# A change to a kernel

A Trainium2 kernel in raw Bass. Each change is traced through the code before it is run; then its result is given, and at the end why.

## The inputs

From the reference program:

~~~python
D_MODEL = 1024
BATCH = 1
SEQ = 256
DEPTH = 2
GRID_W = 64
CTX_LEN = 256
QBLK = 128
ROPE_THETA = 10000.0
EPS = 1e-6
POOL_GROUPS = 4
POOL_CH = 64
POOL_DIM = POOL_GROUPS * POOL_CH
POOL_WINDOWS = (2, 4, 8, 16)
HEAD_DIM = 64
GQA_HEADS = 12
GQA_KV_HEADS = 4
GQA_GROUP = GQA_HEADS // GQA_KV_HEADS
GQA_Q_DIM = GQA_HEADS * HEAD_DIM
GQA_KV_DIM = GQA_KV_HEADS * HEAD_DIM
L0_IN = POOL_DIM + GQA_Q_DIM + 2 * GQA_KV_DIM
L0_MIX = POOL_DIM + GQA_Q_DIM
MLA_HEADS = 8
MLA_NOPE = 64
MLA_ROPE = 32
MLA_QK = MLA_NOPE + MLA_ROPE
MLA_V = 64
MLA_Q_LORA = 384
MLA_KV_LORA = 256
NA_HEADS = 8
NA_HEAD_DIM = 64
NA_DIM = NA_HEADS * NA_HEAD_DIM
NA_ROWS = 8
NA_COLS = 16
L1_IN = MLA_Q_LORA + MLA_KV_LORA + MLA_ROPE + 3 * NA_DIM
L1_MIX = MLA_HEADS * MLA_V + NA_DIM
FFN_DIM = -(-8 * D_MODEL // (3 * 256)) * 256
D_MIX = D_MODEL
GLA_HEADS = 4
GLA_DK = 64
GLA_DV = 128
GLA_QK = GLA_HEADS * GLA_DK
GLA_WIDTH = GLA_HEADS * GLA_DV
GLA_LOWRANK = 16
GLA_TAU = 16.0
GLA_CHUNK = 64
def setup_inputs(seed=0):
    out = dict(first_inputs(seed))
    for name, value in second_inputs(seed + 1).items():
        if name != "x":
            out[name + "_2"] = value
    return out
def setup_inputs(seed=0):
    import zlib
    import numpy as np
    out = dict(_drawn_inputs(seed))
    spreads = {}
    factors = {'l0_norm_mix': 2.675,
     'l0_pool_scale': 2.695,
     'l0_q_gain': 8.0,
     'l0_k_gain': 8.0,
     'l1_norm_mix': 7.551,
     'l1_mla_q_a_gain': 8.0,
     'l1_mla_kv_a_gain': 6.71,
     'l1_mla_q_gain': 8.0,
     'l1_mla_k_gain': 8.0,
     'l1_na_q_gain': 8.0,
     'l1_na_k_gain': 8.0,
     'l1_na_rpb': 8.0,
     'norm1_w_2': 4.784,
     'gla_a_b_2': 4.927,
     'gla_norm_w_2': 8.0,
     'conv_b_2': 30.759,
     'ssd_norm_w_2': 31.259,
     'norm2_w_2': 3.755,
     'final_norm_w_2': 8.113,
     'd_skip_2': 8.0}
    for name, (base, spread) in spreads.items():
        noise = np.random.default_rng([zlib.crc32(name.encode()), seed]).standard_normal(out[name].shape)
        drawn = base * np.exp(spread * noise) if base else spread * noise
        out[name] = jnp.asarray(drawn.astype(out[name].dtype))
    for name, factor in factors.items():
        out[name] = (out[name] * factor).astype(out[name].dtype)
    return out
~~~

## The kernel

This version passes the check below. Parts that the changes do not touch are left out, as marked.

~~~python
# ... lines 1 to 3 stand in the diff
from concourse import mybir
F32 = mybir.dt.float32
BF16 = mybir.dt.bfloat16
I32 = mybir.dt.int32
ALU = mybir.AluOpType
ACT = mybir.ActivationFunctionType
AX = mybir.AxisListType
D, T, PB = 1024, 256, 128
KD = D // PB
EPS = 1e-6
WC = 384
SLOT, SLOTS = KD * WC, 4
PART = 2 * D
HD = 64
GRID_W, NA_COLS, NA_ROWS = 64, 16, 8
NEG = -1.0e30
CQ, NQ, CKV, KR, NK, NV, L1N = 0, 384, 896, 1152, 1184, 1696, 2208
GQ, GK, GV, GG, GA, SZ, SDT, L2N, CONV = 0, 256, 512, 1024, 1536, 1552, 2064, 2072, 768
F0, F2, NE = 2816, 3584, 8
ROWS = {
    0: dict(qk=(0, 1024), pool=(1024, 256)),
    1: dict(qk=(0, 1024), mq=(1024, 768), mk=(1792, 768)),
    2: dict(ab=(0, 256), gn=(256, 128), sn=(384, 512), dtb=(896, 8), alog=(904, 8), dskip=(912, 8),
            fin=(1024, 1024)),
}
ROWW = 2560
COLS, _at = {}, 0
for _n, _w in (("cond", KD * 3), ("ada_b", 4 * 48), ("n_mix", 4 * KD), ("n_ffn", 4 * KD), ("qa", 3),
               ("kva", 2), ("conv_w", 2 * 24), ("conv_b", 2 * 6), ("router", KD * NE)):
    COLS[_n] = (_at, _w)
# ... lines 34 to 39 stand in the diff
class Signal:
    def __init__(self, nc, ctx, name):
        self.sem = ctx.enter_context(nc.semaphore(name))
        self.base = 0
    def at(self, n):
        return self.base + n
    def done(self, n):
        self.base += n
# ... lines 48 to 51 left out
        self.ready = sig("ready")
        self.turned = sig("turned")
        self.evacuated = sig("evacuated")
        self.made = sig("made")
# ... lines 56 to 68 left out
        self.hop_a = sig("hop_a")
        self.hop_b = sig("hop_b")
        self.hop_c = sig("hop_c")
# ... lines 72 to 80 left out
        self.ada_out = sig("ada_out")
        self.gate_made = sig("gate_row_made")
        self.gate_kept = sig("gate_row_kept")
        self.ht_kept = sig("turned_kept")
class Chain:
    def __init__(self, nc, ctx, name):
        self.sem = ctx.enter_context(nc.semaphore(name))
# ... lines 88 to 93 left out
    ctx = ExitStack()
    with ctx:
        build(nc, ctx, d, out)
def build(nc, ctx, d, out):
    def sb(name, shape, dt=F32):
        return ctx.enter_context(nc.sbuf_tensor(name, shape, dt))
    X, XC = sb("x_sb", [PB, 2, D]), sb("ctx_sb", [PB, 2, D])
    XN = sb("normed_or_mix", [PB, 4, D])
    HT = sb("turned", [PB, KD, 512])
    P = sb("projected", [PB, 4 * L1N])
    RING = sb("weights", [PB, SLOTS, SLOT])
    AUX = sb("aux", [PB, 4096])
# ... lines 106 to 109 left out
    ADA = sb("modulations", [PB, 4, 48, 3])
    MA = sb("mod_scale", [PB, 2, KD])
# ... lines 112 to 114 left out
    SQT = sb("square_consts", [PB, len(SQ), PB])
    MKG = sb("gla_mask", [PB, PB], I32)
    ROPE = sb("rope_tables", [PB, 2, 2, 48])
    COUNT = sb("most_tokens", [1, 2], I32)
    SM = sb("small", [PB, 256])
    Z16 = sb("zeros_bf16", [PB, 512], BF16)
    PS = ctx.enter_context(nc.psum_tensor("ps", [PB, 8, 512], F32))
    ident, tri, trig, blkg, negm, ones, iota, fold = (SQT[:, i, :] for i in range(len(SQ)))
    def col(name, i=0, n=1):
        a = COLS[name][0] + i
        return COL[:, a:a + n]
    def row(kind, name):
        a, w = ROWS[kind][name]
        return ROW[:, a:a + w]
    def sig(name):
        return Signal(nc, ctx, name)
    dve_step, act_step = Chain(nc, ctx, "dve_step"), Chain(nc, ctx, "act_step")
    first_in, const_in, x_in, rows_in, out_sem = sig("first_in"), sig("const_in"), sig("x_in"), sig("rows_in"), sig("out_sent")
# ... lines 133 to 137 left out
    expert_kept, expert_out = sig("expert_kept"), sig("expert_out")
    S = Signals(sig)
    plan = []
    def planned(name, n, first=0):
# ... lines 142 to 152 stand in the diff
    planned("l1_ukv", 3)
    planned("ada", 7, 34)
# ... lines 155 to 157 left out
    for layer in range(2):
# ... lines 159 to 162 left out
    place = Place()
# ... lines 164 to 167 left out
    def load_back(sp, src, n):
# ... lines 169 to 172 left out
        else:
            sp.sem_inc(back_in[s].sem, 16)
# ... lines 175 to 218 left out
    def release(eng):
        eng.sem_inc(front_used.sem, 1)
        eng.sem_inc(back_used.sem, 1)
    with nc.Block() as block:
        @block.sync
        def _(sp):
            sp.dma_start(COL[:, :], d["cols"]).then_inc(first_in.sem, 16)
            sp.dma_start(SQT[:, :, :], d["squares"]).then_inc(first_in.sem, 16)
            for n in range(SLOTS):
                load_front(sp, d["ada"][n], n)
                load_back(sp, d["ada"][n], n)
            sp.wait_ge(first_in.sem, 32)
        @block.scalar
        def _(act):
            act.wait_ge(first_in.sem, 32)
            act.wait_ge(cond_cleared.sem, 1)
            act_step(act, act.activation(CS[:, :, 0:3], col("cond", 0, 3 * KD).rearrange("p (a b) -> p a b", b=3),
                                         ACT.Silu))
        @block.vector
        def _(dve):
            dve.memset(CS[:, :, :], 0.0).then_inc(cond_cleared.sem, 1)
            dve_step(dve, dve.memset(Z16[:, :], 0.0))
            dve_step(dve, dve.memset(SM[:, :], 0.0))
            dve_step(dve, dve.memset(SM[:, 0:1], EPS))
            dve_step(dve, dve.memset(SM[:, 1:2], 1.0))
    EPSC, ONEC = SM[:, 0:1], SM[:, 1:2]
    per = WC // PB
    adar = KT[:, :, 0:WC]
# ... lines 247 to 253 stand in the diff
            if i >= 2:
                pe.wait_ge(S.ada_kept.sem, S.ada_kept.at(i - 1))
# ... lines 256 to 261 left out
            mm.then_inc(S.ada_rows.sem, 1)
        rows(0)
# ... lines 264 to 269 stand in the diff
            for m in range(per):
# ... lines 271 to 292 stand in the diff
            s.done(n)
    def feed_batch(block, n):
# ... lines 295 to 325 stand in the diff
                mm = pe.matmul(PS[:, 2 * g + k // 4, k % 4 * PB:(k % 4 + 1) * PB],
                               ADA[:, layer, part * KD + k, c:c + 1].broadcast_to([PB, PB]), ident,
                               start=True, stop=True)
            mm.then_inc(S.gate_made.sem, 1)
    def keep_gate(act, g, gates):
# ... lines 331 to 386 stand in the diff
                        in1=norm, op0=ALU.add, op1=ALU.mult))
                for k in range(KD):
# ... lines 389 to 401 stand in the diff
        S.hop_a.done(1)
        S.hop_b.done(1)
        if rows is not None:
            rows_in.done(16)
    def turn(src, tiles, nb, dst, scale=None):
        with nc.Block() as block:
            @block.tensor
            def _(pe):
                for k in range(tiles):
                    for b in range(nb):
                        t = pe.transpose(PS[:, k, b * PB:(b + 1) * PB], src(b)[:, k * PB:(k + 1) * PB], ident)
                    t.then_inc(S.turned.sem, 1)
            @block.vector
            def _(dve):
                for k in range(tiles):
                    dve.wait_ge(S.turned.sem, S.turned.at(k + 1))
                    if scale is None:
                        dve.tensor_copy(dst(k), PS[:, k, 0:nb * PB])
                    else:
                        dve.tensor_scalar(dst(k), PS[:, k, 0:nb * PB], scale(k), None, ALU.mult)
        S.turned.done(tiles)
    def linear(src, kt, n, blocks, store, first=0, cols_major=0):
# ... lines 424 to 426 left out
        jobs = [(i, c0, w, b) for i, (c0, w) in enumerate(ch) for b in blocks(c0)]
# ... lines 428 to 431 left out
            def _(sp):
                feed(sp, a + SLOTS, a + len(ch) + more + SLOTS)
# ... lines 434 to 472 left out
        a, first = place.n, 2 * len(gates)
        ch = chunks(D)
        jobs = [(i, c0, w, b) for i, (c0, w) in enumerate(ch) for b in range(nb)]
        total = len(jobs)
        bank = lambda i: (i + first) % 8
        with nc.Block() as block:
            @block.sync
            def _(sp):
                feed(sp, a + SLOTS, a + len(ch) + SLOTS)
# ... lines 482 to 502 left out
            def _(act):
                for g in range(len(gates)):
                    keep_gate(act, g, gates)
# ... lines 506 to 610 left out
    def ffn_parts(x, f, o, gates=None, gate=GB):
# ... lines 612 to 697 left out
    def cast_hi_loop(act, which, j, g, before):
# ... lines 699 to 703 left out
        if which == 0:
            act.wait_ge(S.up_done.sem, n + S.up_done.at(1))
            act.activation(gu[parity(j)][0], RING[:, s, 0:2 * D], ACT.Copy).then_inc(S.hi_gu.sem, 1)
        else:
            act.wait_ge(S.down_done.sem, n + S.down_done.at(1))
            act.activation(split[parity(j)][2][0], RING[:, s, 2 * D:3 * D], ACT.Copy).then_inc(S.hi_d.sem, 1)
# ... lines 710 to 714 left out
            def _(sp):
                feed(sp, a + SLOTS, a + n + SLOTS)
            @block.tensor
            def _(pe):
                products(pe)
            @block.scalar
            def _(act):
                silus(act)
            @block.vector
            def _(dve):
                gating(dve)
        ffn_done(n)
        S.hop_d.done(2)
    def moe_parts(he_hi, he_lo, put_t, fc):
        a, n = place.n, fc * NE
        hid = [PS[:, 6 + p, :] for p in range(2)]
        oe = AUX[:, 2048:3072]
        outs = ((0, (4, 5)),)
        rounds = n // SLOTS - 1
        def products(pe):
# ... lines 735 to 744 stand in the diff
                        up(e, j + 1, at + g * SLOTS + (j + 1))
                        down_products(pe, j, at + g * SLOTS + j, outs)
                for j in range(SLOTS):
                    c = fc - SLOTS + j
                    if j < SLOTS - 1:
                        up(e, c + 1, at + (c + 1))
# ... lines 751 to 769 stand in the diff
            pe.wait_ge(expert_out.sem, 2)
# ... lines 771 to 790 left out
        def gating(dve):
# ... lines 792 to 797 left out
            def keep_output(e):
                dve.wait_ge(S.down_done.sem, e * fc + S.down_done.at(fc + 2))
                dve.tensor_copy(oe, PS[:, 4:6, :].rearrange("p a n -> p (a n)")).then_inc(expert_kept.sem, 1)
            dve.sem_inc(S.act_done.sem, 2)
            dve.sem_inc(S.prod.sem, 2)
# ... lines 803 to 817 left out
            dve.tensor_copy(HT[:, 0:4, :], PS[:, 0:4, :]).then_inc(expert_out.sem, 1)
            dve.wait_ge(expert_out.sem, 3)
            for b in range(2):
                for h in range(2):
                    t = AUX[:, (2 * b + h) * 512:(2 * b + h + 1) * 512]
                    dve_step(dve, dve.tensor_tensor(t, PS[:, 4 + 2 * b + h, :], GB[:, h * 512:(h + 1) * 512], ALU.mult))
# ... lines 824 to 868 stand in the diff
        vv = v.rearrange("p h (a s q) -> p h a s q", a=2, s=2)
# ... lines 870 to 879 left out
    def attention(heads, w, kb, scale, q_of, k_of, v_of, out_of, share=1, bias_of=None):
# ... lines 881 to 886 left out
        with nc.Block() as block:
# ... lines 888 to 969 left out
            def _(act):
# ... lines 971 to 973 left out
                def exp(u):
# ... lines 975 to 979 left out
                    act.activation(Pb[:, u % 2, 0:nk], PS[:, u % 2, 0:nk], ACT.Exp, bias=SM[:, 36 + u % 4:37 + u % 4],
                                   scale=1.0 if bias_of is not None else scale,
                                   accum_out=SM[:, 40 + u % 4:41 + u % 4]).then_inc(S.expd.sem, 1)
                def copy_p(u):
# ... lines 984 to 986 left out
                    act.activation(PT[:, u % 2, 0:nk], PS[:, 2 + u % 2, 0:nk], ACT.Copy).then_inc(S.p_copied.sem, 1)
# ... lines 988 to 1002 left out
    ht = lambda k: HT[:, k, :]
    L0 = 1536
    p0 = P[:, 0:4 * L0].rearrange("p (b n) -> p b n", b=4)
    def keep(p):
# ... lines 1007 to 1055 stand in the diff
        attention(12, HD, kb, HD ** -0.5, lambda h, b: p0[:, 2 * s + b, 256 + h * HD:256 + (h + 1) * HD], kv0, vv0,
                  lambda h, b: XN[:, 2 * s + b, 256 + h * HD:256 + (h + 1) * HD], share=3)
# ... lines 1058 to 1065 left out
    modulate([(X, 0, 3, 0), (XC, 0, 3, 1)], col("n_ffn", 0, KD), batch=3,
             gates=[(gate_row, 0, 5, 0), (ctx_gate, 0, 5, 1)])
    ffn(X, F0, 0)
    ffn(XC, F0, T, ctx_gate)
# ... lines 1070 to 1087 stand in the diff
    q96 = EX[:, 0:1536].rearrange("p (b n) -> p b n", b=2)
    k96 = EX[:, 1536:4608].rearrange("p (b n) -> p b n", b=4)
# ... lines 1090 to 1092 left out
    with nc.Block() as block:
        @block.vector
        def _(dve):
            for b in range(4):
                k = nh(k96[:, b, :], 96)
# ... lines 1098 to 1104 stand in the diff
                  (lambda dve, b=b: rope(dve, nh(k96[:, b, :], 96)[:, :, 64:96], b, 32, rot1)) if b < 2 else None)
                 for b in range(4)], batch=7)
# ... lines 1107 to 1109 left out
    bias = AUX[:, :].rearrange("p (h b k) -> p h b k", h=8, b=2)
    with nc.Block() as block:
        @block.scalar
        def _(act):
            act.dma_start(AUX[:, :], d["na_bias"]).then_inc(const_in.sem, 16)
            act.dma_start(EX[:, 0:512], d["na_mask"]).then_inc(const_in.sem, 16)
            act.wait_ge(const_in.sem, 96)
        @block.vector
        def _(dve):
            dve.wait_ge(const_in.sem, 96)
            m = EX[:, 0:512]
            for h in range(8):
                o = AUX[:, h * 512:(h + 1) * 512]
                dve.tensor_tensor(o, o, m, ALU.add)
# ... lines 1124 to 1149 left out
    for layer in range(2):
# ... lines 1151 to 1154 left out
            def _(dve):
                dve.memset(U[:, :, 0:3], 0.0)
# ... lines 1157 to 1215 left out
        with nc.Block() as block:
# ... lines 1217 to 1243 left out
            def _(pe):
# ... lines 1245 to 1259 left out
                pe.wait_ge(S.ready.sem, S.ready.at(3))
# ... lines 1261 to 1268 left out
                for b in range(2):
                    for h in range(4):
                        pe.wait_ge(S.hop_a.sem, S.hop_a.at(h // 2 + 1))
                        pe.wait_ge(S.hop_b.sem, S.hop_b.at(h + 1))
# ... lines 1273 to 1282 left out
        for s, k in ((S.ready, 3), (S.turned, 4), (S.evacuated, 4), (S.scored, 2), (S.hop_a, 2), (S.summed, 8),
                     (S.hop_b, 4), (S.made, 2)):
            s.done(k)
# ... lines 1286 to 1292 stand in the diff
        cw = lambda c, k: col("conv_w", layer * 24 + c * 4 + k)
        x8, dt, da, cum, ecum, el, dx = (SM[:, 32 + 16 * i:48 + 16 * i].rearrange("p (b h) -> p b h", b=2)
# ... lines 1295 to 1298 left out
        with nc.Block() as block:
            feed_batch(block, 4)
            @block.tensor
            def _(pe):
                ada_products(pe, 4)
            @block.vector
            def _(dve):
                dve.tensor_tensor(x8, p2[:, :, SDT:SDT + 8], row(2, "dtb").unsqueeze(1).broadcast_to([PB, 2, 8]),
                                  ALU.add).then_inc(S.hop_a.sem, 1)
                for c in range(6):
# ... lines 1309 to 1314 left out
                    ins.then_inc(S.ready.sem, 1)
                dve.wait_ge(S.hop_b.sem, S.hop_b.at(1))
# ... lines 1317 to 1383 left out
            def _(act):
                act.wait_ge(S.hop_a.sem, S.hop_a.at(1))
                act.activation(ecum, cum, ACT.Exp)
                act.activation(el, el, ACT.Exp).then_inc(S.hop_c.sem, 1)
                for b in range(2):
                    act.wait_ge(S.hop_b.sem, S.hop_b.at(b + 1))
                    act.activation(seg[:, b, :, :], seg[:, b, :, :], ACT.Exp)
# ... lines 1391 to 1396 left out
        with nc.Block() as block:
# ... lines 1398 to 1420 left out
            def _(dve):
                for b in range(2):
# ... lines 1423 to 1426 left out
                    ins.then_inc(S.hop_a.sem, 1)
                dve.wait_ge(S.summed.sem, S.summed.at(1))
                dve.tensor_copy(SS[:, :], PS[:, 7, 0:T]).then_inc(S.evacuated.sem, 1)
# ... lines 1430 to 1444 left out
        S.hop_a.done(2)
        for s in (S.summed, S.evacuated, S.made):
# ... lines 1447 to 1453 stand in the diff
        modulate([(X, lay, 3, 2)], col("n_ffn", lay * KD, KD), gates=[(gate_row, lay, 5, 2)])
        if layer == 0:
# ... lines 1456 to 1458 left out
        lg, ix, h1, h2, gates, sel, pos = (SM[:, 32 + 16 * i:48 + 16 * i].rearrange("p (b e) -> p b e", b=2)
# ... lines 1460 to 1470 left out
        with nc.Block() as block:
            @block.tensor
            def _(pe):
# ... lines 1474 to 1482 left out
                t.then_inc(S.turned.sem, 1)
# ... lines 1484 to 1524 left out
            def _(act):
                act.wait_ge(S.turned.sem, S.turned.at(1))
                for b in range(2):
                    act.activation(XN[:, b, :], PS[:, 4 + 2 * b:6 + 2 * b, :].rearrange("p a n -> p (a n)"), ACT.Copy)
                act.wait_ge(S.hop_a.sem, S.hop_a.at(1))
                act.activation(pd, pd, ACT.Exp).then_inc(S.hop_b.sem, 1)
# ... lines 1531 to 1557 left out
            def _(dve):
                for q in range(2 * KD):
                    k, half = q // 2, q % 2
                    dve.wait_ge(S.made.sem, S.made.at(q + 1))
                    e4 = slice(4 * half, 4 * half + 4)
                    src = PS[:, 4 + q % 4, :].rearrange("p (e q) -> p e q", e=4)
                    dve_step(dve, dve.tensor_copy(HEH[:, e4, k, :], src))
                    dve.tensor_tensor(HEL[:, e4, k, :], src, HEH[:, e4, k, :], ALU.subtract).then_inc(S.evacuated.sem, 1)
            @block.scalar
            def _(act):
                act.wait_ge(S.turned.sem, S.turned.at(1))
                for i in range(4):
                    c = act.activation(putT[:, 2 * i:2 * i + 2, :].rearrange("p e t -> p (e t)"), PS[:, i, :], ACT.Copy)
                c.then_inc(S.ready.sem, 1)
                act.wait_ge(S.turned.sem, S.turned.at(2))
                for i in range(4):
                    act.activation(gate_all[:, 2 * i:2 * i + 2, :].rearrange("p e t -> p (e t)"), PS[:, i, :], ACT.Copy)
# ... lines 1575 to 1584 left out
            def _(sp):
                feed(sp, a + SLOTS, a + n + SLOTS)
            @block.tensor
            def _(pe):
                few = pe.value_load(COUNT[0:1, 0:1], min_val=0, max_val=T) <= PB
                with pe.If(few):
                    gathered[0](pe)
                with pe.Else():
                    general[0](pe)
            @block.scalar
            def _(act):
                few = act.value_load(COUNT[0:1, 0:1], min_val=0, max_val=T) <= PB
                with act.If(few):
                    gathered[1](act)
                with act.Else():
                    general[1](act)
# ... lines 1601 to 1609 left out
        ffn_done(n)
        checkpoint(nc, "s1", X)
# ... lines 1612 to 1631 stand in the diff
                sp.wait_ge(S.made.sem, S.made.at(b + 1))
                sp.dma_start(out[b * PB:(b + 1) * PB, :], XN[:, b, :]).then_inc(out_sem.sem, 16)
            sp.wait_ge(out_sem.sem, 32)
# ... lines 1635 to 1652 left out
def constants():
# ... lines 1654 to 1664 left out
    sq = np.stack([i == j, i <= j, ((i <= j) & same) / 16, same / 16, np.where(i <= j, 0, NEG), np.ones((PB, PB)),
                   np.broadcast_to(j, (PB, PB)), i % 32 == j],
                  1).astype(f)
    rope = np.zeros((PB, 2, 2, 48), f)
    for b in range(2):
        tok = b * PB + np.arange(PB)
        for at, d in ((0, 32), (32, 16)):
# ... lines 1672 to 1678 left out
    c0 = np.clip(q % GRID_W - NA_COLS // 2, 0, GRID_W - NA_COLS)
# ... lines 1680 to 1683 left out
    return dict(pool_m=pool, squares=sq, rope=rope, na_mask=na_mask,
                mask_gla=((i <= j) & same).astype(np.int32)), dr, dc
# ... lines 1686 to 1693 left out
    ada_b = np.concatenate([columns(b) for b in (i["l0_ada_b"], i["l1_ada_b"], i["ada_b_2"][0], i["ada_b_2"][1])], 1)
# ... lines 1695 to 1701 left out
        q, k, v, g, al, z, xs, bm, cm, dt = np.split(i["w_in_2"][n], np.cumsum([256, 256, 512, 512, 16, 512, 512, 128,
                                                                             128]), axis=1)
# ... lines 1704 to 1717 left out
    n_mix = [columns(v) for v in (i["l0_norm_mix"], i["l1_norm_mix"], i["norm1_w_2"])]
# ... lines 1719 to 1723 left out
    rows = np.zeros((4, ROWW), np.float32)
    def put(r, kind, name, v):
        at, w = ROWS[kind][name]
        rows[r, at:at + w] = v
    put(0, 0, "qk", np.concatenate([np.tile(i["l0_q_gain"], 12), np.tile(i["l0_k_gain"], 4)]))
    put(0, 0, "pool", i["l0_pool_scale"])
    put(1, 1, "qk", np.concatenate([np.tile(i["l1_na_q_gain"], 8), np.tile(i["l1_na_k_gain"], 8)]))
# ... lines 1731 to 1749 left out
~~~

## The check

Each version is built for the chip and then run in the instruction-level simulator with its race detector on. The run must end, and the outputs must be finite and agree with the reference within bounds. A version can fail by a data race, a semaphore race, a deadlock, NaN or inf, wrong values, a read of memory that it has not written, or a refusal by the build. The simulator fills memory that was never written with NaN and refuses most reads of bytes that still belong to an earlier tile.

## Change 1, to the kernel above

~~~diff
--- before.py
+++ after.py
@@ -1,3 +1,4 @@
+import itertools
 from contextlib import ExitStack
 import numpy as np
 import concourse.bass as bass
@@ -34,6 +35,7 @@
     _at += _w
 COLW = _at
 FFNS = ("l0_ffn", "l1_ffn", "ffn2", "moe")
+GUESS = 1597463007.0
 SQ = ("ident", "tri", "trig", "blkg", "negm", "ones", "iota", "fold")
 def chunks(n):
     return [(a, min(WC, n - a)) for a in range(0, n, WC)]
@@ -142,11 +144,12 @@
         plan.extend((name, first + i) for i in range(n))
     planned("ada", 6)
     planned("l0_w_in", len(chunks(1536)))
-    planned("ada", 13, 6)
+    planned("ada", 10, 6)
     planned("l0_w_out", len(chunks(D)))
-    planned("ada", 3, 19)
+    planned("ada", 3, 16)
     planned("l0_ffn", F0 // PB)
     planned("l0_ffn", F0 // PB)
+    planned("ada", 3, 19)
     planned("l1_w_in", len(chunks(L1N)))
     planned("ada", 12, 22)
     planned("l1_uq", 2)
@@ -247,7 +250,7 @@
     gate_row = GB[:, :]
     strips = PB // 32
     ada = ADA[:, :, :, :].rearrange("p l t c -> p (l t) c")
-    def ada_products(pe, n):
+    def ada_products(pe, n, between=None, ahead=None):
         a = place.n
         def rows(i):
             arrived(pe, a + i)
@@ -264,6 +267,10 @@
         for i in range(n):
             if i + 1 < n:
                 rows(i + 1)
+            if i == 0 and between is not None:
+                between()
+            if i == n - 1 and ahead is not None:
+                ahead()
             pe.wait_ge(S.ada_kept.sem, S.ada_kept.at(i + 1))
             if i >= 1:
                 pe.wait_ge(S.ada_out.sem, S.ada_out.at(i))
@@ -271,22 +278,26 @@
                 t = pe.matmul(PS[:, 7, 4 * m:4 * m + 3], adar[:, i % 2, m * PB:(m + 1) * PB], fold[:, 0:3],
                               start=True, stop=True)
             t.then_inc(S.ada_cols.sem, 1)
-    def ada_copies(act, i):
-        c = plan[place.n + i][1]
+    def keep_rows(act, i):
         act.wait_ge(S.ada_rows.sem, S.ada_rows.at(i + 1))
         if i >= 2:
             act.wait_ge(S.ada_cols.sem, S.ada_cols.at(i - 1))
         release(act)
         act.activation(adar[:, i % 2, :], PS[:, 5 + i % 2, 0:WC], ACT.Copy).then_inc(S.ada_kept.sem, 1)
+    def keep_cols(act, i):
+        c = plan[place.n + i][1]
         act.wait_ge(S.ada_cols.sem, S.ada_cols.at(i + 1))
         act.activation(ada[:, c * per:(c + 1) * per, :],
                        PS[:, 7, 0:4 * per].rearrange("p (m c) -> p m c", c=4)[:, :, 0:3],
                        ACT.Copy).then_inc(S.ada_out.sem, 1)
+    def ada_copies(act, i):
+        keep_rows(act, i)
+        keep_cols(act, i)
     def ada_bias(dve, n):
         c = plan[place.n][1]
         o = ada[:, c * per:(c + n) * per, :]
         dve.wait_ge(S.ada_out.sem, S.ada_out.at(n))
-        dve.tensor_tensor(o, o, col("ada_b", c * per, n * per).unsqueeze(2).broadcast_to([PB, n * per, 3]), ALU.add)
+        return dve.tensor_tensor(o, o, col("ada_b", c * per, n * per).unsqueeze(2).broadcast_to([PB, n * per, 3]), ALU.add)
     def ada_done(n):
         place.n += n
         for s in (S.ada_rows, S.ada_kept, S.ada_cols, S.ada_out):
@@ -295,31 +306,16 @@
         @block.sync
         def _(sp):
             feed(sp, place.n + SLOTS, place.n + n + SLOTS)
-    with nc.Block() as block:
-        feed_batch(block, 6)
-        @block.tensor
-        def _(pe):
-            ada_products(pe, 6)
-        @block.scalar
-        def _(act):
-            act.dma_start(X[:, :, :], d["x"]).then_inc(x_in.sem, 16)
-            act.dma_start(XC[:, :, :], d["ctx"]).then_inc(x_in.sem, 16)
-            act.dma_start(MKG[:, :], d["mask_gla"]).then_inc(const_in.sem, 16)
-            act.dma_start(ROPE[:, :, :, :], d["rope"]).then_inc(const_in.sem, 16)
-            for i in range(6):
-                ada_copies(act, i)
-            act.wait_ge(const_in.sem, 32)
-            act.wait_ge(x_in.sem, 32)
-        @block.vector
-        def _(dve):
-            ada_bias(dve, 6)
-    ada_done(6)
-    def refine(dve, r, ss, t, n):
-        dve_step(dve, dve.tensor_scalar(ss, ss, 1.0 / n, EPS, ALU.mult, ALU.add))
-        dve_step(dve, dve.tensor_tensor(t, r, r, ALU.mult))
-        dve_step(dve, dve.tensor_tensor(t, t, ss, ALU.mult))
-        dve_step(dve, dve.tensor_scalar(t, t, -0.5, 1.5, ALU.mult, ALU.add))
-        return dve.tensor_tensor(r, r, t, ALU.mult)
+    def rsqrt(dve, r, v, u):
+        dve_step(dve, dve.tensor_scalar(r.bitcast(I32), v.bitcast(I32), -0.5, GUESS, ALU.mult, ALU.add))
+        dve_step(dve, dve.tensor_scalar(v, v, -0.5, None, ALU.mult))
+        for i in range(3):
+            dve_step(dve, dve.tensor_tensor(u, r, r, ALU.mult))
+            dve_step(dve, dve.tensor_tensor(u, u, v, ALU.mult))
+            last = dve.scalar_tensor_tensor(out=r, in0=u, scalar=1.5, in1=r, op0=ALU.add, op1=ALU.mult)
+            if i < 2:
+                dve_step(dve, last)
+        return last
     def gate_products(pe, gates):
         for g, (dst, layer, part, c) in enumerate(gates):
             for k in range(KD):
@@ -331,56 +327,81 @@
         act.wait_ge(S.gate_made.sem, S.gate_made.at(g + 1))
         act.activation(gates[g][0], PS[:, 2 * g:2 * g + 2, :].rearrange("p a n -> p (a n)"),
                        ACT.Copy).then_inc(S.gate_kept.sem, 1)
-    def modulate(streams, norm, rows=None, batch=0, gates=()):
-        bank = lambda k: (k + 2 * len(gates)) % 8
+    def modulate(streams, norm, rows=None, batch=0, gates=(), own=False, begin=()):
+        bank = lambda k: (k + 2 * len(gates)) % 5
         nb = 2 * len(streams)
         xs = [st[0][:, b, :] for st in streams for b in range(2)]
+        r, ss, u = (SM[:, a:a + nb] for a in (16, 8, 20))
         with nc.Block() as block:
             feed_batch(block, batch)
             @block.scalar
             def _(act):
+                for to, at, sem in begin:
+                    act.dma_start(to, d[at]).then_inc(sem.sem, 16)
                 if rows is not None:
                     act.dma_start(ROW[:, :], d["rows"][rows].partition_broadcast(PB)).then_inc(rows_in.sem, 16)
+                early = batch - 3 if begin else 0
+                for i in range(early):
+                    ada_copies(act, i)
+                if begin:
+                    act.wait_ge(x_in.sem, 32)
                 for b in range(0, nb, 2):
-                    act_step(act, act.activation(XN[:, b, :], xs[b], ACT.Square, accum_out=SM[:, 8 + b:9 + b]))
-                act.wait_ge(S.hop_c.sem, S.hop_c.at(nb // 2))
-                act_step(act, act.activation(SM[:, 12:12 + nb], SM[:, 8:8 + nb], ACT.Ln, bias=EPSC, scale=1.0 / D))
-                act.activation(SM[:, 16:16 + nb], SM[:, 12:12 + nb], ACT.Exp, scale=-0.5).then_inc(S.hop_a.sem, 1)
-                if gates:
-                    keep_gate(act, 0, gates)
+                    sq = act.activation(XN[:, b, :], xs[b], ACT.Square, accum_out=SM[:, 8 + b:9 + b])
+                sq.then_inc(S.hop_a.sem, 1)
+                for i in range(early, min(early + 2, batch)):
+                    keep_rows(act, i)
+                    if begin:
+                        keep_cols(act, i)
                 act.wait_ge(S.hop_b.sem, S.hop_b.at(1))
                 for b in range(0, nb, 2):
                     act.activation(XN[:, b, :], xs[b], ACT.Copy, scale=SM[:, 16 + b:17 + b]).then_inc(S.ready.sem, 1)
-                for g in range(1, len(gates)):
+                for g in range(len(gates)):
                     keep_gate(act, g, gates)
-                for i in range(batch):
-                    ada_copies(act, i)
+                if begin:
+                    for i in range(early + 2, batch):
+                        ada_copies(act, i)
+                else:
+                    for i in range(batch):
+                        keep_cols(act, i)
+                        if i + 2 < batch:
+                            keep_rows(act, i + 2)
                 if rows is not None:
                     act.wait_ge(rows_in.sem, rows_in.at(16))
             @block.tensor
             def _(pe):
-                gate_products(pe, gates)
+                turns = iter(range(KD))
+                def turn_some(n):
+                    for k in itertools.islice(turns, n):
+                        if k == 0:
+                            pe.wait_ge(S.ready.sem, S.ready.at(nb // 2))
+                            pe.wait_ge(S.hop_c.sem, S.hop_c.at(nb))
+                        if k < 5 and bank(k) < 2 * len(gates):
+                            pe.wait_ge(S.gate_kept.sem, S.gate_kept.at(bank(k) // 2 + 1))
+                        if k >= 5:
+                            pe.wait_ge(S.ht_kept.sem, S.ht_kept.at(k - 4))
+                        for b in range(nb):
+                            t = pe.transpose(PS[:, bank(k), b * PB:(b + 1) * PB], XN[:, b, k * PB:(k + 1) * PB], ident)
+                        t.then_inc(S.turned.sem, 1)
                 if batch:
-                    ada_products(pe, batch)
-                    pe.wait_ge(S.ada_out.sem, S.ada_out.at(batch))
-                pe.wait_ge(S.ready.sem, S.ready.at(nb // 2))
-                pe.wait_ge(S.hop_c.sem, S.hop_c.at(nb))
-                for k in range(KD):
-                    if bank(k) < 2 * len(gates):
-                        pe.wait_ge(S.gate_kept.sem, S.gate_kept.at(bank(k) // 2 + 1))
-                    for b in range(nb):
-                        t = pe.transpose(PS[:, bank(k), b * PB:(b + 1) * PB], XN[:, b, k * PB:(k + 1) * PB], ident)
-                    t.then_inc(S.turned.sem, 1)
+                    ada_products(pe, batch, between=lambda: gate_products(pe, gates), ahead=lambda: turn_some(5))
+                else:
+                    gate_products(pe, gates)
+                turn_some(KD)
             @block.vector
             def _(dve):
+                if begin:
+                    dve.wait_ge(x_in.sem, 32)
                 for b in range(1, nb, 2):
                     dve_step(dve, dve.tensor_tensor(XN[:, b, :], xs[b], xs[b], ALU.mult))
-                    dve.reduce_sum(SM[:, 8 + b:9 + b], XN[:, b, :], AX.X).then_inc(S.hop_c.sem, 1)
+                    dve_step(dve, dve.reduce_sum(SM[:, 8 + b:9 + b], XN[:, b, :], AX.X))
                 dve.wait_ge(S.hop_a.sem, S.hop_a.at(1))
-                refine(dve, SM[:, 16:16 + nb], SM[:, 8:8 + nb], SM[:, 20:20 + nb], D).then_inc(S.hop_b.sem, 1)
+                dve_step(dve, dve.tensor_scalar(ss, ss, 1.0 / D, EPS, ALU.mult, ALU.add))
+                rsqrt(dve, r, ss, u).then_inc(S.hop_b.sem, 1)
                 dve.wait_ge(S.hop_b.sem, S.hop_b.at(1))
                 for b in range(1, nb, 2):
-                    dve.tensor_scalar(XN[:, b, :], xs[b], SM[:, 16 + b:17 + b], None, ALU.mult).then_inc(S.hop_c.sem, 1)
+                    dve.tensor_scalar(XN[:, b, :], xs[b], SM[:, 16 + b:17 + b], None, ALU.mult).then_inc(S.hop_c.sem, 2)
+                if own:
+                    dve_step(dve, ada_bias(dve, batch))
                 for s, (_, layer, part, c) in enumerate(streams):
                     dve_step(dve, dve.scalar_tensor_tensor(
                         out=MA[:, s, :], in0=ADA[:, layer, (part + 1) * KD:(part + 2) * KD, c], scalar=1.0,
@@ -389,13 +410,15 @@
                     dve.wait_ge(S.turned.sem, S.turned.at(k + 1))
                     for s, (_, layer, part, c) in enumerate(streams):
                         o = slice(s * 256, s * 256 + 256)
-                        dve.tensor_scalar(HT[:, k, o], PS[:, bank(k), o], MA[:, s, k:k + 1],
-                                          ADA[:, layer, part * KD + k, c:c + 1], ALU.mult, ALU.add)
-                if batch:
+                        kept = dve.tensor_scalar(HT[:, k, o], PS[:, bank(k), o], MA[:, s, k:k + 1],
+                                                 ADA[:, layer, part * KD + k, c:c + 1], ALU.mult, ALU.add)
+                    kept.then_inc(S.ht_kept.sem, 1)
+                if batch and not own:
                     ada_bias(dve, batch)
         S.ready.done(nb // 2)
         S.hop_c.done(nb)
         S.turned.done(KD)
+        S.ht_kept.done(KD)
         S.gate_made.done(len(gates))
         S.gate_kept.done(len(gates))
         ada_done(batch)
@@ -735,10 +758,18 @@
             def up(e, j, c):
                 up_products(pe, j, c, hid, PB, lambda k: he_hi[:, bass.ds(e * D + k * PB, PB)],
                             lambda k: he_lo[:, bass.ds(e * D + k * PB, PB)])
-            def expert(e, last=False):
+            def scatter(e):
+                pe.wait_ge(expert_kept.sem, e + 1)
+                for k in range(KD):
+                    pe.matmul(PS[:, k // 2, k % 2 * T:(k % 2 + 1) * T], oe[:, k * PB:(k + 1) * PB],
+                              put_t[:, bass.ds(e, 1), :].rearrange("p o t -> p (o t)"), start=False, stop=False,
+                              skip_group_check=True)
+            def expert(e, first=False, last=False):
                 at = e * fc
                 for j in range(SLOTS):
                     up(e, j + 1, at + (j + 1))
+                    if j == 0 and not first:
+                        scatter(e - 1)
                     down_products(pe, j, at + j, outs, start=(j == 0))
                 with pe.Fori(1, fc // SLOTS - 1) as g:
                     for j in range(SLOTS):
@@ -751,19 +782,16 @@
                     elif not last:
                         up(e + 1, c + 1, at + (c + 1))
                     down_products(pe, c, at + c, outs, stop=(j == SLOTS - 1))
-                pe.wait_ge(expert_kept.sem, e + 1)
-                for k in range(KD):
-                    pe.matmul(PS[:, k // 2, k % 2 * T:(k % 2 + 1) * T], oe[:, k * PB:(k + 1) * PB],
-                              put_t[:, bass.ds(e, 1), :].rearrange("p o t -> p (o t)"), start=False, stop=False,
-                              skip_group_check=True)
             for bank in range(4):
                 pe.matmul(PS[:, bank, :], Z16[:, 0:PB], Z16[:, :], start=True, stop=False)
             pe.sem_inc(S.up_done.sem, 2)
             pe.sem_inc(S.down_done.sem, 2)
             up(0, 0, 0)
-            with pe.Fori(0, NE - 1) as e:
+            expert(0, first=True)
+            with pe.Fori(1, NE - 1) as e:
                 expert(e)
             expert(NE - 1, last=True)
+            scatter(NE - 1)
             for bank in range(4):
                 mm = pe.matmul(PS[:, bank, :], Z16[:, 0:PB], Z16[:, :], start=False, stop=True)
             mm.then_inc(expert_out.sem, 1)
@@ -824,45 +852,62 @@
                     xo = X[:, b, h * 512:(h + 1) * 512]
                     dve.tensor_tensor(xo, xo, t, ALU.add)
         return products, silus, gating
-    def head_norm(jobs, batch=0):
+    def head_norm(jobs, batch=0, pool=None):
+        at, spots = 0, []
+        for v, *_ in jobs:
+            spots.append(slice(at, at + v.shape[1]))
+            at += v.shape[1]
+        ss, r, u = (SM[:, 32 + 64 * i:32 + 64 * i + at] for i in range(3))
+        widths = [(w, [spots[i] for i, job in enumerate(jobs) if job[0].shape[2] == w])
+                  for w in sorted({job[0].shape[2] for job in jobs}, reverse=True)]
         with nc.Block() as block:
             if batch:
                 feed_batch(block, batch)
                 @block.tensor
                 def _(pe):
+                    if pool is not None:
+                        pool[0](pe)
                     ada_products(pe, batch)
             @block.vector
             def _(dve):
                 for i, (v, gain, tmp, post) in enumerate(jobs):
-                    h, w = v.shape[1], v.shape[2]
-                    dve_step(dve, dve.tensor_tensor(tmp, v, v, ALU.mult))
-                    dve.reduce_sum(SM[:, 32 + 16 * (i % 4):32 + 16 * (i % 4) + h], tmp, AX.X).then_inc(S.hop_a.sem, 1)
-                    r = SM[:, 96 + 16 * (i % 4):96 + 16 * (i % 4) + h]
-                    dve.wait_ge(S.hop_b.sem, S.hop_b.at(i + 1))
-                    a = 16 * (i % 4)
-                    dve_step(dve, refine(dve, r, SM[:, 32 + a:32 + a + h], SM[:, 160 + a:160 + a + h], w))
-                    dve_step(dve, dve.tensor_tensor(v, v, r.unsqueeze(2).broadcast_to([PB, h, w]), ALU.mult))
+                    dve.wait_ge(S.hop_a.sem, S.hop_a.at(i + 1))
+                    if v.shape[1] > 1:
+                        dve_step(dve, dve.reduce_sum(ss[:, spots[i]], tmp[i % 2], AX.X))
+                    dve.sem_inc(S.hop_b.sem, 1)
+                for w, those in widths:
+                    c = slice(those[0].start, those[-1].stop)
+                    dve_step(dve, dve.tensor_scalar(ss[:, c], ss[:, c], 1.0 / w, EPS, ALU.mult, ALU.add))
+                dve_step(dve, rsqrt(dve, r, ss, u))
+                for i, (v, gain, tmp, post) in enumerate(jobs):
+                    dve_step(dve, dve.tensor_tensor(v, v, r[:, spots[i]].unsqueeze(2).broadcast_to(list(v.shape)),
+                                                    ALU.mult))
                     if gain is not None:
                         dve_step(dve, dve.tensor_tensor(v, v, gain, ALU.mult))
                     if post is not None:
                         post(dve)
+                if pool is not None:
+                    pool[1](dve)
                 if batch:
                     ada_bias(dve, batch)
             @block.scalar
             def _(act):
+                if pool is not None:
+                    pool[2](act)
                 for i, (v, gain, tmp, post) in enumerate(jobs):
-                    h, w = v.shape[1], v.shape[2]
-                    act.wait_ge(S.hop_a.sem, S.hop_a.at(i + 1))
-                    s = 16 * (i % 4)
-                    act_step(act, act.activation(SM[:, 160 + s:160 + s + h], SM[:, 32 + s:32 + s + h], ACT.Ln,
-                                                 bias=EPSC, scale=1.0 / w))
-                    act.activation(SM[:, 96 + s:96 + s + h], SM[:, 160 + s:160 + s + h], ACT.Exp,
-                                   scale=-0.5).then_inc(S.hop_b.sem, 1)
-                    for c in range(batch * i // len(jobs), batch * (i + 1) // len(jobs)):
-                        ada_copies(act, c)
+                    if i >= 2:
+                        act.wait_ge(S.hop_b.sem, S.hop_b.at(i - 1))
+                    if v.shape[1] > 1:
+                        act.activation(tmp[i % 2], v, ACT.Square).then_inc(S.hop_a.sem, 1)
+                    else:
+                        act.activation(tmp[i % 2], v, ACT.Square, accum_out=ss[:, spots[i]]).then_inc(S.hop_a.sem, 1)
+                for c in range(batch):
+                    ada_copies(act, c)
         S.hop_a.done(len(jobs))
         ada_done(batch)
         S.hop_b.done(len(jobs))
+        if pool is not None:
+            pool[3]()
     def rope(dve, v, b, tab, tmp):
         q = v.shape[2] // 4
         h = v.shape[1]
@@ -1007,49 +1052,46 @@
         def store(dve, ps, b, c0, w):
             return dve.tensor_copy(p[:, b, c0:c0 + w], ps)
         return store
-    modulate([(X, 0, 0, 0), (XC, 0, 0, 1)], col("n_mix", 0, KD), rows=0)
-    linear(ht, KD, L0, lambda c0: range(4), keep(p0))
-    qk = [p0[:, b, 256:1280].rearrange("p (h w) -> p h w", w=HD) for b in range(4)]
-    scr = HT[:, 0:2, :].rearrange("p a b -> p (a b)")
-    rot = HT[:, 4:8, :].rearrange("p a b -> p (a b)")
-    gain = row(0, "qk").rearrange("p (h w) -> p h w", w=HD)
-    head_norm([(qk[b], gain, scr.rearrange("p (h w) -> p h w", w=HD),
-                (lambda dve, b=b: (rope(dve, qk[b][:, 0:8, :], b, 0, rot), rope(dve, qk[b][:, 8:16, :], b, 0, rot)))
-                if b < 2 else None) for b in range(4)], batch=13)
     pool_m = AUX[:, 0:2048].rearrange("p (k g t) -> p k g t", k=2, g=4)
     pool_w = EX[0:64, 0:256]
     dT = EX[0:64, 512:2560].rearrange("p (g t) -> p g t", g=4)
-    with nc.Block() as block:
-        @block.scalar
-        def _(act):
-            act.dma_start(AUX[:, 0:2048], d["pool_m"]).then_inc(const_in.sem, 16)
-            act.dma_start(pool_w, d["pool_w"]).then_inc(const_in.sem, 16)
-            act.wait_ge(const_in.sem, 64)
-        @block.tensor
-        def _(pe):
-            pe.wait_ge(const_in.sem, 64)
-            for g in range(4):
-                for s in range(2):
-                    for k in range(2):
-                        mm = pe.matmul(PS[0:64, g, s * T:(s + 1) * T], p0[:, 2 * s + k, g * 64:(g + 1) * 64],
-                                       pool_m[:, k, g, :], start=(k == 0), stop=(k == 1))
-                mm.then_inc(S.made.sem, 1)
-            for g in range(4):
-                pe.wait_ge(S.evacuated.sem, S.evacuated.at(g + 1))
-                for b in range(4):
-                    mm = pe.matmul(PS[:, 4 + b, g * 64:(g + 1) * 64], dT[:, g, b * PB:(b + 1) * PB],
-                                   pool_w[:, g * 64:(g + 1) * 64], start=True, stop=True)
+    modulate([(X, 0, 0, 0), (XC, 0, 0, 1)], col("n_mix", 0, KD), rows=0, batch=6, own=True,
+             begin=((X[:, :, :], "x", x_in), (XC[:, :, :], "ctx", x_in), (MKG[:, :], "mask_gla", const_in),
+                    (ROPE[:, :, :, :], "rope", const_in), (AUX[:, 0:2048], "pool_m", const_in),
+                    (pool_w, "pool_w", const_in)))
+    linear(ht, KD, L0, lambda c0: range(4), keep(p0))
+    qk = [p0[:, b, 256:1280].rearrange("p (h w) -> p h w", w=HD) for b in range(4)]
+    scr = [HT[:, 2 * i:2 * i + 2, :].rearrange("p a b -> p (a b)").rearrange("p (h w) -> p h w", w=HD)
+           for i in range(2)]
+    rot = HT[:, 4:8, :].rearrange("p a b -> p (a b)")
+    gain = row(0, "qk").rearrange("p (h w) -> p h w", w=HD)
+    def pool_products(pe):
+        pe.wait_ge(const_in.sem, 64)
+        for g in range(4):
+            for s in range(2):
+                for k in range(2):
+                    mm = pe.matmul(PS[0:64, g, s * T:(s + 1) * T], p0[:, 2 * s + k, g * 64:(g + 1) * 64],
+                                   pool_m[:, k, g, :], start=(k == 0), stop=(k == 1))
             mm.then_inc(S.made.sem, 1)
-        @block.vector
-        def _(dve):
-            for g in range(4):
-                dve.wait_ge(S.made.sem, S.made.at(g + 1))
-                dve.tensor_copy(dT[:, g, :], PS[0:64, g, :]).then_inc(S.evacuated.sem, 1)
-            dve.wait_ge(S.made.sem, S.made.at(5))
+        for g in range(4):
+            pe.wait_ge(S.evacuated.sem, S.evacuated.at(g + 1))
             for b in range(4):
-                dve.tensor_tensor(XN[:, b, 0:256], PS[:, 4 + b, 0:256], row(0, "pool"), ALU.mult)
-    S.made.done(5)
-    S.evacuated.done(4)
+                mm = pe.matmul(PS[:, 4 - b // 2 * 4, b % 2 * T + g * 64:b % 2 * T + (g + 1) * 64],
+                               dT[:, g, b * PB:(b + 1) * PB], pool_w[:, g * 64:(g + 1) * 64], start=True, stop=True)
+        mm.then_inc(S.made.sem, 1)
+    def pool_scales(dve):
+        dve.wait_ge(S.made.sem, S.made.at(5))
+        for b in range(4):
+            dve.tensor_tensor(XN[:, b, 0:256], PS[:, 4 - b // 2 * 4, b % 2 * T:(b % 2 + 1) * T], row(0, "pool"), ALU.mult)
+    def pool_copies(act):
+        for g in range(4):
+            act.wait_ge(S.made.sem, S.made.at(g + 1))
+            act.activation(dT[:, g, :], PS[0:64, g, :], ACT.Copy).then_inc(S.evacuated.sem, 1)
+    def pool_done():
+        S.made.done(5)
+        S.evacuated.done(4)
+    head_norm([(qk[b], gain, scr, (lambda dve, b=b: rope(dve, qk[b], b, 0, rot)) if b < 2 else None)
+               for b in range(4)], batch=10, pool=(pool_products, pool_scales, pool_copies, pool_done))
     kv0 = lambda h, j: p0[:, (2, 3, 0, 1)[j], 1024 + h * HD:1024 + (h + 1) * HD]
     vv0 = lambda h, j: p0[:, (2, 3, 0, 1)[j], 1280 + h * HD:1280 + (h + 1) * HD]
     for s, kb in ((0, 4), (1, 2)):
@@ -1070,18 +1112,19 @@
     checkpoint(nc, "l0", X)
     checkpoint(nc, "l0c", XC)
     p1 = P[:, :].rearrange("p (b n) -> p b n", b=4)
-    modulate([(X, 1, 0, 0), (XC, 1, 0, 1)], col("n_mix", KD, KD), rows=1)
+    modulate([(X, 1, 0, 0), (XC, 1, 0, 1)], col("n_mix", KD, KD), rows=1, batch=3, own=True)
     linear(ht, KD, L1N, lambda c0: range(4) if c0 + WC > CKV else range(2), keep(p1))
     lat = XN[:, 0:2, :].rearrange("p a b -> p (a b)")
     cqT = lat[:, 0:768].rearrange("p (k t) -> p k t", k=3)
     ckvT = lat[:, 768:1792].rearrange("p (k t) -> p k t", k=2)
     tmp = XN[:, 2:4, :].rearrange("p a b -> p (a b)")
     nh = lambda v, w: v.rearrange("p (h w) -> p h w", w=w)
-    head_norm([(nh(p1[:, b, CQ:CQ + 384], 384), None, nh(tmp[:, 0:384], 384), None) for b in range(2)]
-              + [(nh(p1[:, b, CKV:CKV + 256], 256), None, nh(tmp[:, 0:256], 256), None) for b in range(4)]
-              + [(nh(p1[:, b, NQ:NQ + 512], 64), nh(row(1, "qk")[:, 0:512], 64), nh(tmp[:, 0:512], 64), None)
+    two = lambda w, n: [nh(tmp[:, i * D:i * D + n], w) for i in range(2)]
+    head_norm([(nh(p1[:, b, CQ:CQ + 384], 384), None, two(384, 384), None) for b in range(2)]
+              + [(nh(p1[:, b, CKV:CKV + 256], 256), None, two(256, 256), None) for b in range(4)]
+              + [(nh(p1[:, b, NQ:NQ + 512], 64), nh(row(1, "qk")[:, 0:512], 64), two(64, 512), None)
                  for b in range(2)]
-              + [(nh(p1[:, b, NK:NK + 512], 64), nh(row(1, "qk")[:, 512:1024], 64), nh(tmp[:, 0:512], 64), None)
+              + [(nh(p1[:, b, NK:NK + 512], 64), nh(row(1, "qk")[:, 512:1024], 64), two(64, 512), None)
                  for b in range(4)], batch=12)
     turn(lambda b: p1[:, b, CQ:CQ + 384], 3, 2, lambda k: cqT[:, k, :], lambda k: col("qa", k))
     turn(lambda b: p1[:, b, CKV:CKV + 256], 2, 4, lambda k: ckvT[:, k, :], lambda k: col("kva", k))
@@ -1098,7 +1141,7 @@
                 dve.tensor_copy(k[:, :, 0:64], nh(kvp[:, b, :], 128)[:, :, 0:64])
                 dve.tensor_copy(k[:, :, 64:96], p1[:, b, KR:KR + 32].unsqueeze(1).broadcast_to([PB, 8, 32]))
     rot1 = lat
-    t96 = nh(tmp[:, 0:768], 96)
+    t96 = two(96, 768)
     head_norm([(nh(q96[:, b, :], 96), nh(row(1, "mq"), 96), t96,
                 (lambda dve, b=b: rope(dve, nh(q96[:, b, :], 96)[:, :, 64:96], b, 32, rot1))) for b in range(2)]
               + [(nh(k96[:, b, :], 96), nh(row(1, "mk"), 96), t96,
@@ -1286,7 +1329,7 @@
         mixv = XN[:, 0:2, :]
         o4 = [og[:, b, :].rearrange("p (h v) -> p h v", h=4) for b in range(2)]
         gn = row(2, "gn").unsqueeze(1).broadcast_to([PB, 4, PB])
-        sc4 = AUX[:, 0:512].rearrange("p (h v) -> p h v", h=4)
+        sc4 = [AUX[:, i * 512:(i + 1) * 512].rearrange("p (h v) -> p h v", h=4) for i in range(2)]
         def gated(dve, b):
             dve_step(dve, dve.tensor_tensor(mixv[:, b, 0:512], og[:, b, :], gs[:, b, :], ALU.mult))
         head_norm([(o4[b], gn, sc4, (lambda dve, b=b: gated(dve, b))) for b in range(2)], batch=4)
@@ -1447,7 +1490,7 @@
             s.done(1)
         def into_mix(dve, b):
             dve_step(dve, dve.tensor_tensor(mixv[:, b, 512:1024], y[:, b, :], row(2, "sn"), ALU.mult))
-        head_norm([(nh(y[:, b, :], 512), None, nh(AUX[:, 2048:2560], 512), (lambda dve, b=b: into_mix(dve, b)))
+        head_norm([(nh(y[:, b, :], 512), None, [nh(AUX[:, 2048 + 512 * i:2560 + 512 * i], 512) for i in range(2)], (lambda dve, b=b: into_mix(dve, b)))
                    for b in range(2)], batch=2)
         turned_linear(2, [(gate_row, lay, 2, 2)], add_gated(X))
         checkpoint(nc, f"s{layer}_mix", X)
@@ -1612,20 +1655,17 @@
     with nc.Block() as block:
         @block.scalar
         def _(act):
-            for b in range(2):
-                act_step(act, act.activation(XN[:, b, :], X[:, b, :], ACT.Square, accum_out=SM[:, 8 + b:9 + b]))
-            act_step(act, act.activation(SM[:, 12:14], SM[:, 8:10], ACT.Ln, bias=EPSC, scale=1.0 / D))
-            act.activation(SM[:, 16:18], SM[:, 12:14], ACT.Exp, scale=-0.5).then_inc(S.hop_a.sem, 1)
-            act.wait_ge(S.hop_b.sem, S.hop_b.at(1))
-            for b in range(2):
-                act.activation(XN[:, b, :], X[:, b, :], ACT.Copy, scale=SM[:, 16 + b:17 + b]).then_inc(S.ready.sem, 1)
+            act.activation(XN[:, 0, :], X[:, 0, :], ACT.Square, accum_out=SM[:, 8:9]).then_inc(S.hop_a.sem, 1)
         @block.vector
         def _(dve):
+            dve_step(dve, dve.tensor_tensor(XN[:, 1, :], X[:, 1, :], X[:, 1, :], ALU.mult))
+            dve_step(dve, dve.reduce_sum(SM[:, 9:10], XN[:, 1, :], AX.X))
             dve.wait_ge(S.hop_a.sem, S.hop_a.at(1))
-            refine(dve, SM[:, 16:18], SM[:, 8:10], SM[:, 20:22], D).then_inc(S.hop_b.sem, 1)
+            dve_step(dve, dve.tensor_scalar(SM[:, 8:10], SM[:, 8:10], 1.0 / D, EPS, ALU.mult, ALU.add))
+            dve_step(dve, rsqrt(dve, SM[:, 16:18], SM[:, 8:10], SM[:, 20:22]))
             for b in range(2):
-                dve.wait_ge(S.ready.sem, S.ready.at(b + 1))
-                dve.tensor_tensor(XN[:, b, :], XN[:, b, :], row(2, "fin"), ALU.mult).then_inc(S.made.sem, 1)
+                dve.scalar_tensor_tensor(out=XN[:, b, :], in0=X[:, b, :], scalar=SM[:, 16 + b:17 + b],
+                                         in1=row(2, "fin"), op0=ALU.mult, op1=ALU.mult).then_inc(S.made.sem, 1)
         @block.sync
         def _(sp):
             for b in range(2):
~~~

### Trace

1. Hunks in diff order.
- `itertools` and `GUESS` are added.
- Plan: ada becomes 6 / 10 at 6 / 3 at 16 / 3 at 19 (before `l1_w_in`).
- `ada_products` gains `between` and `ahead`. `ada_copies` is split into `keep_rows` and `keep_cols`.
- The opening block is removed. `rsqrt` replaces `refine`.
- `modulate`: banks mod 5, early row copies, interleaved turns, `ht_kept`, `own`, `begin`.
- MoE: `scatter(e-1)` moves into the next expert, and expert 0 is peeled.
- `head_norm`: ACT squares into two scratch tiles, one rsqrt for all jobs, and the pool work as hooks.
- Layer 0 sends pool loads from `begin`. Layer 1 uses `two(...)`. GLA and SSD scratch are doubled in AUX. The final norm is rewritten.

2. Plan against calls. `per` is 3, so one layer's 48 columns are 16 chunks. `modulate` 0 reads parts 0 and 1, tiles 0..15, inside chunks 0..5: batch 6. `head_norm` takes 10, chunks 6..15, so all of layer 0 is complete before its part 2 to 5 readers. The ffn `modulate` has `batch=3`: chunks 16..18. Layer 1 `modulate` has `batch=3, own=True`: 19..21, which reaches tile 17 of layer 1, past the 15 needed. Then 12 at 22. The lists agree.

3. Does the first `modulate` deadlock? `early = 3`. ACT runs copies 0, 1, 2, waits x_in 32, squares, raises hop_a, then rows and cols 3 and 4.
- PE at i=3 issues rows(4) after kept 3, then cols 3 after kept 4 and out 3. At i=4 it issues rows(5) after kept 4, then cols 4. So ACT's `keep_cols(4)` is met.
- At i=5 `ahead` waits ready 2 and hop_c 4. ACT waits hop_b, which DVE gives after hop_a, then copies, then runs `ada_copies(5)`. rows(5) is already issued, and cols 5 follows the five turns.
- DVE waits ada_out 6 in `ada_bias` before any HT write. Turns 0..4 need no `ht_kept`, so there is no cycle. Turn 5 waits `ht_kept.at(1)`, which comes afterwards.

4. Batch 3 with two gates. ACT keeps rows 0 and 1 before hop_b.
- PE: rows 0, rows 1, gates, kept 1, cols 0; rows 2 (kept 1), kept 2, then out 1.
- ACT meanwhile passes ready, both `keep_gate`, `keep_cols(0)` (out 1), `keep_rows(2)` (cols 1 and rows 3 present), then `keep_cols(1)`.
- PE cols 1, then the turns, kept 3, out 2, cols 2. All are met. With batch 0, `min(2, 0)` gives no trips.

5. PSUM banks. With two gates the turns use 4, 0, 1, 2, 3, then 4, 0, 1. k=1 and 2 wait gate_kept 1; k=3 and 4 wait 2. k=5 waits ht_kept 1, which is k=0's read; k=7 waits 3, which is k=2's. Ada holds 5, 6 and 7, and no turn reaches them. Row bank reuse waits `ada_kept.at(i - 1)`, and bank 7 waits `ada_out.at(i)`. The Trainium skill counts any two engines in one bank and quadrant as a collision, and each such pair here has a wait between.

6. hop_c: DVE now adds 2 on each of nb/2 scalings, so nb=4 reaches 4 and nb=2 reaches 2, as waited. The skill's overview says compute semaphores increment by 1. Is a completion increment of 2 refused? The passing code shows larger immediates only through `sem_inc(..., 2)`. The printed lines do not settle it, so a small risk stays.

7. `rsqrt`: the int32 bits are converted to fp32, times -0.5 plus 1597463007, and written back as int32. Rounding near 1e9 costs about a hundred bit units, about 1e-5 relative. v becomes -v/2, u = r·r·v, r = (u+1.5)·r. Three Newton steps bring a 3% guess to fp32 level. Every dependent pair has `dve_step`; the last result is followed by a hop_b wait or a step. v is at least EPS, hence positive.

8. Who orders the constants now? The removed block waited const_in 32. ROPE is first read by DVE in `head_norm`. PE waits const_in 64 (four loads of 16), raises made; ACT copies, then squares and raises hop_a; DVE waits hop_a before rope. That chain orders ROPE. AUX and EX pool data are read by PE after the same wait. The later wait for 96 equals 64 + 32. X is waited by both ACT and DVE at 32.

9. Pool hooks. Phase 1 writes banks 0..3, and ACT evacuates each. Phase 2 writes bank 4 for b=0,1 and bank 0 for b=2,3, columns `b % 2 * T + g * 64`, ending at 512. Bank 0 is first rewritten after evacuated 1, its own read. DVE reads after made 5. PE reads p0 columns 0..255 while DVE changes 256..1279. EX is also live beside `adar` in the batch 7 head norm up to column 4608, so pool data at 0..2559 does not meet `adar` there.

10. `head_norm` sums: layer 0 has 64 heads, so ss 32..95, r 96..159, u 160..223, inside 256. Layer 1 has 2+4+16+32 = 54; the 96-wide call has 48. Width groups are contiguous. Scratch i%2 is rewritten by ACT after `hop_b.at(i - 1)`, which follows job i-2's reduce. DVE changes v only after every hop_a. HT scratch is columns 0..1 and 2..3, and rot is 4..7.

11. Rope with 16 heads instead of 8: are its temporaries within 2048 columns? Those lines are left out. Two full copies of 1024 fit; more cannot be checked. GLA scratch now takes AUX 512..1023 and SSD scratch 2560..3071; whether live data sits there is also left out.

12. MoE. Expert 1: up(1,1), then scatter(0) waits expert_kept 1, then down(1,0) with start. So banks 4 and 5 are still read out first. `keep_output(0)` needs only down_done of expert 0, already issued, so DVE can reach it without the new PE position. `oe` is overwritten by `keep_output(1)` only after expert 1's last down, behind scatter(0) in PE order. Middle e=3 scatters 2 with wait 3. After expert 7, `scatter(7)` waits 8. Each expert is scattered once, into banks 0..3, which `up` (6, 7) does not touch.

13. Final norm: ACT squares tile 0 and raises hop_a; DVE sums tile 1 with steps, waits, forms r with a step, then writes both XN tiles. The output DMA waits made 1 and 2.

14. Weighing: no fault was found in the printed lines. The riskiest new access is DVE's ROPE read without its own wait, closed by `pe.wait_ge(const_in.sem, 64)` through made and hop_a. What remains is hidden AUX liveness, rope's scratch and the increment of 2. The forecast is a pass.

Verdict before the run: it passes the check (chance of passing: 77 in 100).

### Result

The version passed the check. It also gave the right result on a Trainium2 chip.

## Why change 1 passed

A near version deadlocked:

~~~text
DeadlockException: Deadlock detected!
simulate(): machine quiescent with 34 timeline(s) still parked — deadlock:
  core 0 I-2994: parked on SemWait { wait: SyncWait { sync_type: semaphore, id: 149, ant_name: Some("ada_cols"), wait_mode: sem_ge_imm, wait_value: Some(19), wait_reg: None }, receive_overhead_ns: 8 }
  core 0 I-3072: parked on SemWait { wait: SyncWait { sync_type: semaphore, id: 152, ant_name: Some("gate_row_kept"), wait_mode: sem_ge_imm, wait_value: Some(4), wait_reg: None }, receive_overhead_ns: 29 }
[cut]
~~~

From that version to this one:

~~~diff
--- before.py
+++ after.py
@@ -356,6 +356,6 @@
                 for b in range(0, nb, 2):
                     act.activation(XN[:, b, :], xs[b], ACT.Copy, scale=SM[:, 16 + b:17 + b]).then_inc(S.ready.sem, 1)
-                if gates:
-                    keep_gate(act, 0, gates)
+                for g in range(len(gates)):
+                    keep_gate(act, g, gates)
                 if begin:
                     for i in range(early + 2, batch):
@@ -366,6 +366,4 @@
                         if i + 2 < batch:
                             keep_rows(act, i + 2)
-                for g in range(1, len(gates)):
-                    keep_gate(act, g, gates)
                 if rows is not None:
                     act.wait_ge(rows_in.sem, rows_in.at(16))
~~~

The easiest place to break is the ffn `modulate` with `batch=3` and two gates. `ada_products` now calls `ahead()` at the last `i`, before that batch's last column products, so PE must finish five turns first. `bank(k)` is `(k + 4) % 5`, so turns 0 to 4 use banks 4, 0, 1, 2, 3. Banks 2 and 3 hold gate 1, so turn 3 waits `S.gate_kept.at(2)`.

On ACT, `for g in range(len(gates)): keep_gate(act, g, gates)` stands before the `keep_cols` loop. `gate_products` was issued through `between` at `i == 0`, so both gates are kept without the last columns, and PE passes turn 3 and issues them.

The near version kept gate 1 only after that loop. Earlier batches are 6 + 10 = 16, so `ada_cols` >= 19 is the third column set: likely ACT in `keep_cols(act, 2)`. `gate_row_kept` >= 4 is likely PE at turn 3, a base of 2 plus 2, where the base rests on a left-out earlier call. PE needed gate 1 kept; ACT needed PE's last columns first. The message does not name the engines or the pair.

The deciding rule comes from the code: each engine takes its waits in program order, so no wait may stand ahead of the increment that its partner needs before it can meet that wait. The two waits that the message prints fit that cycle.

The trace in hindsight. The forecast was right. Step 4 decided it, by running "both `keep_gate`" before `keep_cols(0)`; step 5 adds that "k=3 and 4 wait 2". Together they close the cycle that the near version ran into.

Step 6 is false in "only through `sem_inc(..., 2)`": the passing code also prints `sp.sem_inc(back_in[s].sem, 16)`.

The result settles step 6's doubt about `then_inc(S.hop_c.sem, 2)`: the build and the chip run took it. It also settles step 11's doubts on rope scratch and AUX liveness, which rested on left-out lines, as far as this run shows. Step 14 named the ROPE read as riskiest; the gate order was the nearer hazard.

To carry over. When transposes are moved ahead of the last products of a batch on PE, list every semaphore they wait on and check that the engine that raises each one does so before any wait of its own that needs those last products.
